# A change to a kernel

A Trainium2 kernel in Tile. Each change is traced through the code before it is run; then its result is given, and at the end why.

## The inputs

From the reference program:

~~~python
D_MODEL = 1024
BATCH = 1
SEQ = 512
DEPTH = 1
N_META = 16
D_MIX = D_MODEL
GLA_HEADS = 4
GLA_DK = D_MIX // 4 // GLA_HEADS
GLA_DV = D_MIX // 2 // GLA_HEADS
GLA_RANK = 16
GLA_TAU = 16.0
GLA_CHUNK = 64
GLA_PAD = GLA_CHUNK - N_META
SWA_HEADS = 8
SWA_KV_HEADS = 2
SWA_GROUP = SWA_HEADS // SWA_KV_HEADS
SWA_HD = D_MIX // 2 // SWA_HEADS
SWA_WINDOW = 128
SWA_BLOCK = 128
ROPE_DIM = SWA_HD // 4
ROPE_THETA = 500000.0
D_FF = 4 * D_MODEL
EPS = 1e-5
IN_SIZES = (GLA_HEADS * GLA_DK,
            GLA_HEADS * GLA_DK,
            GLA_HEADS * GLA_DV,
            GLA_HEADS * GLA_DV,
            GLA_RANK,
            SWA_HEADS * SWA_HD,
            SWA_KV_HEADS * SWA_HD,
            SWA_KV_HEADS * SWA_HD)
D_IN = sum(IN_SIZES)
CHUNK = 64
Q_BLOCK = 128
EPS_2 = 1e-6
DA_HEADS = 8
DA_HEAD_DIM = 64
DA_WIDTH = DA_HEADS * 2 * DA_HEAD_DIM
ROPE_THETA_2 = 10000.0
ML_HEADS = 4
ML_WIDTH = D_MODEL
ML_HEAD_DIM = ML_WIDTH // ML_HEADS
CONV_WIDTH = 4
D_FF_2 = 2816
def setup_inputs(seed=0):
    out = dict(first_inputs(seed))
    for name, value in second_inputs(seed + 1).items():
        if name != "x":
            out[name + "_2"] = value
    return out
def setup_inputs(seed=0):
    import zlib
    import numpy as np
    out = dict(_drawn_inputs(seed))
    spreads = {}
    factors = {'norm_mix_w': 2.874,
     'gla_norm_w': 5.855,
     'sinks': 64.0,
     'norm_ff_w': 3.049,
     'lambda_q1_2': 23.524,
     'lambda_k1_2': 64.0,
     'lambda_q2_2': 4.304,
     'lambda_k2_2': 2.802,
     'g_subln_2': 4.623,
     'conv_b_2': 8.0,
     'ml_skip_2': 8.0,
     'g_mlnorm_2': 7.05,
     'g_ff2_2': 3.032}
    for name, (base, spread) in spreads.items():
        noise = np.random.default_rng([zlib.crc32(name.encode()), seed]).standard_normal(out[name].shape)
        drawn = base * np.exp(spread * noise) if base else spread * noise
        out[name] = __import__('jax').numpy.asarray(drawn.astype(out[name].dtype))
    for name, factor in factors.items():
        out[name] = (out[name] * factor).astype(out[name].dtype)
    return out
~~~

## The kernel

This version passes the check below. Parts that the changes do not touch are left out, as marked.

~~~python
# ... lines 1 to 3 stand in the diff
import concourse.tile as tile
from concourse import mybir
F32 = mybir.dt.float32
F32R = mybir.dt.float32r
I32 = mybir.dt.int32
U8 = mybir.dt.uint8
BF16 = mybir.dt.bfloat16
AF = mybir.ActivationFunctionType
ALU = mybir.AluOpType
AX = mybir.AxisListType
PSUM = bass.MemoryType.PSUM
P = 128
T = 512
D = 1024
KT = D // P
NB = T // P
NMETA = 16
NEG = -1.0e30
EPS1 = 1e-5
EPS2 = 1e-6
# ... lines 24 to 31 stand in the diff
    x = (np.cos(np.pi * (np.arange(n) + 0.5) / n) + 1) / 2
    c = np.polynomial.chebyshev.Chebyshev.fit(x, np.log1p(x) / x, 8, domain=[0, 1])
    p = c.convert(kind=np.polynomial.Polynomial)
    return [float(v) for v in p.coef]
class Kern:
    def __init__(self, tc, I, O, ctx):
        self.tc, self.nc, self.I, self.O = tc, tc.nc, I, O
        self.ctx = ctx
        ep = ctx.enter_context
        self.cst = ep(tc.tile_pool(name="cst", bufs=1))
        self.wp = ep(tc.tile_pool(name="wp", bufs=3))
# ... lines 43 to 49 stand in the diff
        if name in self.O:
            if ap.dtype != F32:
                ap = ap.bitcast(F32)
            self.nc.sync.dma_start(out=self.O[name], in_=ap)
    def load_consts(self):
        nc, c, I = self.nc, self.cst, self.I
# ... lines 56 to 64 left out
        nc.scalar.activation(out=self.sm.tile([P, 1], F32, name="warm", tag="warm", bufs=1), in_=self.ones[:, 0:1], func=AF.Copy)
# ... lines 66 to 69 left out
        nc, wp = self.nc, self.wp
        raw = wp.tile([P, KT, P], F32, name="raw", tag="raw", bufs=3)
        wh, wl = dst or (wp.tile([P, KT, P], F32R, name=t, tag=t, bufs=3) for t in ("wh", "wl"))
# ... lines 73 to 83 left out
    def mm3(self, ps, wh, wl, xh, xl, nk=KT, order=None):
        mm = self.nc.tensor.matmul
# ... lines 86 to 90 left out
    def mm3k(self, ps, ah, al, bh, bl, k, last=KT - 1):
        mm = self.nc.tensor.matmul
        mm(ps, lhsT=al, rhs=bh, start=(k == 0), stop=False)
        mm(ps, lhsT=ah, rhs=bl, start=False, stop=False)
        mm(ps, lhsT=ah, rhs=bh, start=False, stop=(k == last))
    def tok_major(self, name, i0, xh, xl, extra=None):
        ps = [self.mmps() for _ in range(NB)]
        for k2 in range(4):
            wh, wl = self.wtile(name, i0 + k2)
            wh, wl = (w.rearrange("p (a b) m -> p a (b m)", a=2) for w in (wh, wl))
            for j in range(NB):
                s = slice(j * P, (j + 1) * P)
                for kk in range(2):
                    k = 2 * k2 + kk
                    self.mm3k(ps[j], xh[:, k, s], xl[:, k, s], wh[:, kk], wl[:, kk], k)
            if extra:
                for kk in range(2):
# ... lines 108 to 122 stand in the diff
        return self.bank("at")
    def gemm(self, name, i, xh, xl, nk=KT, order=None, w=None):
        wh, wl = w or self.wtile(name, i, nk)
        ps = self.mmps()
        self.mm3(ps, wh, wl, xh, xl, nk, order)
        return ps
    def rsqrt(self, out, x, scale, eps):
# ... lines 130 to 133 left out
        nc.vector.tensor_scalar(out=v, in0=x, scalar1=scale, scalar2=eps, op0=ALU.mult, op1=ALU.add)
        nc.vector.tensor_scalar(out=t.bitcast(I32), in0=v.bitcast(I32), scalar1=1, scalar2=None, op0=ALU.arith_shift_right)
        nc.vector.tensor_scalar(out=out.bitcast(I32), in0=t.bitcast(I32), scalar1=-1.0, scalar2=float(0x5F3759DF), op0=ALU.mult, op1=ALU.add)
# ... lines 137 to 140 left out
    def ssq_add(self, st, src, k, scale=None):
# ... lines 142 to 147 left out
        sq = self.wk.tile([P, T], F32, name="sq", tag="sq")[:, :n]
# ... lines 149 to 154 left out
        ps = self.atps()
# ... lines 156 to 161 left out
    def bcast(self, rcol):
        nc = self.nc
        nb = rcol.shape[-1]
        dg = self.wk.tile([P, NB, P], F32, name="dg", tag="dg", bufs=1)[:, :nb]
        nc.vector.tensor_tensor(out=dg, in0=self.ident.unsqueeze(1).to_broadcast([P, nb, P]),
                                in1=rcol.unsqueeze(2).to_broadcast([P, nb, P]), op=ALU.mult)
        ps = self.atps()[:, :nb * P]
        nc.tensor.matmul(ps, lhsT=self.ones, rhs=dg.rearrange("p a b -> p (a b)"), start=True, stop=True)
        return ps
    def block1(self):
        nc, tc = self.nc, self.tc
        ld = nc.scalar.dma_start
        I = self.I
        mm = nc.tensor.matmul
        act = nc.scalar.activation
        V = nc.vector
# ... lines 178 to 180 left out
        with tc.tile_pool(name="a1", bufs=1) as ap:
            self.attention1(ap)
        self.rpe = ExitStack()
        self.res = self.rpe.enter_context(tc.tile_pool(name="rp", bufs=1)).tile([P, KT, T], F32, name="res")
        res = self.res
        for k in range(0, KT, 2):
            nc.sync.dma_start(out=res[:, k:k + 2], in_=I["xT"][:, k:k + 2])
# ... lines 188 to 203 stand in the diff
        rp = self.bcast(rc)
        R = self.wk.tile([P, T], F32, name="R", tag="R", bufs=1)
        act(out=R, in_=rp, func=AF.Copy)
        with tc.tile_pool(name="hid", bufs=1) as hp:
            t0 = 0
            for ci, ch in enumerate(FF1_CH):
                hh = []
                for t in range(ch):
                    ps = self.gemm("w_ff1", t0 + t, vh, vl)
                    r = self.wk.tile([P, T], F32, name="r1", tag="e1")
                    V.scalar_tensor_tensor(out=r, in0=ps, scalar=0.0, in1=R, op0=ALU.max, op1=ALU.mult)
                    h = hp.tile([P, T], F32R, name="hh", tag="hh", bufs=11)
# ... lines 216 to 218 left out
                    hh.append((h, l))
                    self.ada_step(t % 2)
                for m in range(KT):
                    wh, wl = self.wtile(f"w_ff2_{ci}", m, ch)
                    ps = self.mmps()
                    for k, (h, l) in enumerate(hh):
                        self.mm3k(ps, wh[:, k], wl[:, k], h, l, k, ch - 1)
                    V.tensor_tensor(out=res[:, m], in0=ps, in1=res[:, m], op=ALU.add)
# ... lines 227 to 233 left out
    def ada_start(self, pool):
        nc = self.nc
        self.adp = pool
        self.mods = self.cst.tile([P, 72], F32, name="mods")
        self.sh, self.G = [None] * 3, [None] * 3
        self.ada_i = 0
# ... lines 240 to 247 stand in the diff
            i = self.ada_i
            if i >= 72:
# ... lines 250 to 253 left out
            ins = nc.vector.tensor_tensor_reduce(out=j, in0=w, in1=self.cb, scale=0.5, scalar=self.vec("b_ada_2", 72)[:, i:i + 1],
                                                 op0=ALU.mult, op1=ALU.add, accum_out=self.mods[:, i:i + 1])
            self.tc.keep_in_program_order(ins)
            self.ada_i += 1
    def ada_gain(self, i):
        V, c = self.nc.vector, self.cst
        mod = lambda j: self.mods[:, 8 * j:8 * j + 8]
        assert self.ada_i >= 24 * i + 16
        self.sh[i] = mod(3 * i)
        g = self.G[i] = c.tile([P, KT], F32, name=f"G{i}")
        V.scalar_tensor_tensor(out=g, in0=mod(3 * i + 1), scalar=1.0, in1=self.vec(("g_ff1_2", "g_mix_2", "g_ff2_2")[i]), op0=ALU.add, op1=ALU.mult)
# ... lines 265 to 285 left out
    def boundary_scales(self):
        V = self.nc.vector
        sm = self.sm
        r1 = sm.tile([P, NB], F32, name="rc", tag="rc")
        self.rsqrt(r1, self.col_sums(self.acc1), 1.0 / D, EPS1)
        s2 = sm.tile([P, NB], F32, name="s2", tag="s2")
        V.tensor_tensor(out=s2, in0=self.col_sums(self.acc2), in1=r1, op=ALU.mult)
        V.tensor_tensor(out=s2, in0=s2, in1=r1, op=ALU.mult)
        r2 = sm.tile([P, NB], F32, name="r2", tag="r2")
        self.rsqrt(r2, s2, 1.0 / D, EPS2)
        V.tensor_tensor(out=r2, in0=r2, in1=r1, op=ALU.mult)
        return r2, r1
    def norm_scale(self, st):
        ps = self.col_sums(st)
# ... lines 300 to 307 left out
        nc, V = self.nc, self.nc.vector
        if j == 0:
            self.pb = self.sm.tile([P, 8], F32, name="pb", tag="pb")
        raw = self.wp.tile([P, KT, P], F32, name="raw", tag="raw", bufs=3)
        nc.sync.dma_start(out=raw.rearrange("p k m -> p (k m)"), in_=self.I[name][j])
        a = self.wk.tile([P, P], F32, name="pa", tag="pa")
        V.tensor_scalar(out=a, in0=raw[:, 0], scalar1=self.sh[i][:, 0:1], scalar2=None, op0=ALU.mult)
# ... lines 315 to 318 left out
        V.tensor_copy(out=self.pb[:, j:j + 1], in_=pb[:, 0:1])
# ... lines 320 to 325 left out
        V, act = self.nc.vector, self.nc.scalar.activation
# ... lines 327 to 332 left out
    def ffn(self, n, i, scale, pre, u, each, ada=None, final=False):
        nc, V, act, mm = self.nc, self.nc.vector, self.nc.scalar.activation, self.nc.tensor.matmul
        res, wgu, wd = self.res, f"wgu{n}", f"wd{n}"
        with self.tc.tile_pool(name=f"hid_{n}", bufs=1) as hp:
            gt = None
            t0 = 0
            for ci, ch in enumerate(FFN_CH):
                hh = []
                def hidden(r):
                    h = hp.tile([P, T], F32R, name="hh", tag="hh", bufs=10)
# ... lines 343 to 345 left out
                for t in range(ch):
                    if ci == 0 and t < NPRE:
# ... lines 348 to 353 left out
                        pg, pu = ps[2 * t], ps[2 * t + 1]
                        bg, bu = pb[:, 2 * t:2 * t + 1], pb[:, 2 * t + 1:2 * t + 2]
                        r = self.wk.tile([P, T], F32, name="sg", tag="e1")
                        r2 = self.wk.tile([P, T], F32, name="su", tag="e2")
# ... lines 358 to 366 left out
                    pg = self.gemm(wgu, 2 * (t0 + t), *u)
# ... lines 368 to 383 left out
                if final and ci == len(FFN_CH) - 1:
                    ws = []
                    for c in range(2):
                        cs = slice(c * T // 2, (c + 1) * T // 2)
# ... lines 388 to 410 left out
    def block2(self):
        nc, tc, I = self.nc, self.tc, self.I
        V, act = nc.vector, nc.scalar.activation
        A, B = (self.uh, self.ul), (self.vh, self.vl)
# ... lines 415 to 424 left out
        self.ffn(1, 0, self.boundary_scales, A, B, each, ada=True)
# ... lines 426 to 432 left out
        self.ue = ExitStack()
        B = self.second_set()
# ... lines 435 to 460 left out
    def mix(self, scale, pre):
        nc, tc, I = self.nc, self.tc, self.I
        V, act, mm, tr = nc.vector, nc.scalar.activation, nc.tensor.matmul, nc.tensor.transpose
# ... lines 464 to 468 left out
        ps = [self.gemm("w_g", j, *pre) for j in range(4)]
        self.modulate(1, Rp, (self.uh, self.ul))
        pb2 = self.sm.tile([P, 8], F32, name="pb2", tag="pb")
        V.tensor_scalar(out=pb2[:, :4], in0=pb[:, :4], scalar1=0.5, scalar2=None, op0=ALU.mult)
# ... lines 473 to 481 left out
        with tc.tile_pool(name="g4", bufs=1) as g4:
# ... lines 483 to 495 left out
            with tc.tile_pool(name="m1", bufs=1) as m1:
# ... lines 497 to 503 left out
                pg = self.bank("pg")
                prev = None
                for h in range(4):
                    cur = self.ml_conv(h, m1, cw)
                    if prev:
                        self.ml_gate_in(h - 1, prev, cgs, pg)
# ... lines 510 to 512 left out
                self.ml_gate_in(3, prev, cgs, pg)
            rj.close()
            with tc.tile_pool(name="m1g", bufs=1) as m1:
                X, rest = self.ml_gates(m1, pg)
                self.va.append(self.va_half(0))
# ... lines 518 to 524 stand in the diff
                gm = self.sm.tile([P, 16], F32, name="gm", tag="gm", bufs=1)
                V.tensor_scalar(out=gm[:, :8], in0=self.vec("g_mlnorm_2"), scalar1=0.5, scalar2=None, op0=ALU.mult)
                V.tensor_scalar(out=gm[:, 8:], in0=self.vec("ml_skip_2"), scalar1=0.5, scalar2=None, op0=ALU.mult)
                for h in range(4):
                    self.ml_head(h, m2, mkT, gm, cols, em)
            self.ya = []
            with tc.tile_pool(name="d", bufs=1) as dp:
                cs = unit()
                c2, s2 = cs[:, :T], cs[:, T:2 * T]
                nc.scalar.dma_start(out=c2, in_=I["cos2"])
# ... lines 535 to 541 stand in the diff
                        qk.append(self.diff_qk(h + 2, c2, s2, True))
# ... lines 543 to 549 stand in the diff
                    for j, nm, y in ((1, "w_pb", self.yb), (0, "w_pa", self.ya)):
                        tg = mg.tile([P, T], F32, name="tg", tag="tg", bufs=6)
# ... lines 552 to 556 left out
                        t = self.wk.tile([P, T], F32, name="mt", tag=f"e{j + 1}")
                        V.scalar_tensor_tensor(out=t, in0=tg, scalar=1.0, in1=ps, op0=ALU.add, op1=ALU.mult)
                        r.append(t)
                    V.tensor_tensor(out=r[0], in0=r[0], in1=r[1], op=ALU.add)
                    act(out=self.uh[:, m], in_=r[0], func=AF.Copy, scale=0.5)
# ... lines 562 to 575 left out
    def ml_conv(self, h, m1, cw):
        nc, V, act = self.nc, self.nc.vector, self.nc.scalar.activation
# ... lines 578 to 582 left out
        for i in range(2):
# ... lines 584 to 590 left out
            th = self.wk.tile([P, T], F32, name="cth", tag="e2")
# ... lines 592 to 597 left out
    def gate_weights(self, h):
# ... lines 599 to 605 left out
        ps = self.mmps()
# ... lines 607 to 619 left out
        pt = self.atps()
# ... lines 621 to 623 left out
    def ml_qkv(self, h, xs):
        nc, V, act = self.nc, self.nc.vector, self.nc.scalar.activation
# ... lines 626 to 628 left out
        half = lambda t: t.rearrange("p (a b) -> p a b", a=2)[:, :, :T]
# ... lines 630 to 632 left out
        for which, dst in enumerate((q, k)):
# ... lines 634 to 658 left out
    def ml_gates(self, m1, pg):
        nc, V, act, mm, tr = self.nc, self.nc.vector, self.nc.scalar.activation, self.nc.tensor.matmul, self.nc.tensor.transpose
# ... lines 661 to 669 left out
        V.scalar_tensor_tensor(out=p, in0=fz, scalar=0.0, in1=p, op0=ALU.min, op1=ALU.subtract)
# ... lines 671 to 678 left out
        V.tensor_tensor(out=X[0:4], in0=ig, in1=bb, op=ALU.subtract)
# ... lines 680 to 685 left out
        def rest():
            pt = self.atps()
# ... lines 688 to 692 left out
            em = sm.tile([P, NB, 4], F32, name="em", tag="em_", bufs=1)
# ... lines 694 to 715 left out
    def ml_head(self, h, m2, mkT, gm, cols, em):
        nc, V, act, mm, tr = self.nc, self.nc.vector, self.nc.scalar.activation, self.nc.tensor.matmul, self.nc.tensor.transpose
        sm = self.sm
        q, k, v = self.q[h], self.k[h], self.v[h]
        W = m2.tile([P, 10, P], F32, name="W", tag="W", bufs=2)
        nc.sync.dma_start(out=W.rearrange("p a b -> p (a b)"), in_=self.rows[h:h + 1].to_broadcast([P, 10 * P]))
        sc = []
# ... lines 723 to 730 left out
            s = m2.tile([P, n], F32, name="sc", tag=f"sc{j}", bufs=1)
# ... lines 732 to 734 left out
        for i in range(NB):
            pn = self.bank("pn")
# ... lines 737 to 744 left out
        V.scalar_tensor_tensor(out=r, in0=den, scalar=-1.0, in1=den, op0=ALU.mult, op1=ALU.max)
        V.tensor_tensor(out=r, in0=r, in1=em[:, :, h], op=ALU.max)
        V.reciprocal(out=r, in_=r)
        ss = sm.tile([P, NB], F32, name="ss", tag="ss")
        jk = self.wk.tile([P, T], F32, name="sq", tag="sq")
# ... lines 750 to 753 left out
        V.tensor_tensor(out=rs, in0=rs, in1=r, op=ALU.mult)
        for i in range(NB):
            V.tensor_scalar(out=nt[:, i, :256], in0=nt[:, i, :256], scalar1=rs[:, i:i + 1], scalar2=None, op0=ALU.mult)
        for f in range(2):
            m = 2 * h + f
            po = self.gemm("w_op", m, self.uh, self.ul)
            th = self.wk.tile([P, T], F32, name="oth", tag="e2")
# ... lines 761 to 763 left out
            pt = self.bank("pt")
# ... lines 765 to 775 left out
        act, V = self.nc.scalar.activation, self.nc.vector
        ps = self.tok_major("w_va", 4 * i, self.uh, self.ul)
# ... lines 778 to 788 left out
        nc, V, act = self.nc, self.nc.vector, self.nc.scalar.activation
# ... lines 790 to 796 left out
        V.tensor_tensor(out=s[:, 2:3], in0=s[:, 1:2], in1=s[:, 0:1], op=ALU.subtract)
        V.tensor_scalar(out=s[:, 2:3], in0=s[:, 2:3], scalar1=-0.2, scalar2=None, op0=ALU.add)
        V.tensor_scalar(out=s[:, 3:4], in0=self.vec("g_subln_2", 1), scalar1=0.8, scalar2=None, op0=ALU.mult)
        return s[:, 2:3], s[:, 3:4]
    def diff_qk(self, h, c2, s2, gate=False):
        nc, V = self.nc, self.nc.vector
# ... lines 803 to 819 left out
    def diff_head(self, h, dp, qk, va, nlam, g8):
        nc, V, act, mm, tr = self.nc, self.nc.vector, self.nc.scalar.activation, self.nc.tensor.matmul, self.nc.tensor.transpose
        sm = self.sm
        q, k = qk
        vv = va[h // 4]
        dv = slice((h % 4) * P, (h % 4 + 1) * P)
        Z = sm.tile([P, NB, 2], F32, name="dZ", tag="dZ")
        rz = sm.tile([P, NB, 2], F32, name="drz", tag="drz")
        po = self.bank("po")
        ss = sm.tile([P, NB], F32, name="ss", tag="ss")
        jk = self.wk.tile([P, T], F32, name="sq", tag="sq")
        for i in (2, 3, 1, 0):
# ... lines 832 to 838 stand in the diff
            V.memset(ps[0:64, :, n - 64:n], NEG)
            V.reduce_max(out=mx, in_=ps[:, :, :n], axis=AX.X)
            V.tensor_scalar(out=mx, in0=mx, scalar1=-0.125, scalar2=None, op0=ALU.mult)
            for c in range(2):
                p = dp.tile([P, T], F32, name=f"p{c}", tag=f"p{c}", bufs=2)
                act(out=p[:, :n], in_=ps[:, c, :n], func=AF.Exp, scale=0.125, bias=mx[:, c:c + 1], accum_out=Z[:, i, c:c + 1])
                pp.append(p)
            V.reciprocal(out=rz[:, i], in_=Z[:, i])
            cf = sm.tile([P, 1], F32, name="cf", tag="cf", bufs=4)
            V.scalar_tensor_tensor(out=cf, in0=rz[:, i, 1:2], scalar=nlam, in1=Z[:, i, 0:1], op0=ALU.mult, op1=ALU.mult)
            V.scalar_tensor_tensor(out=pp[0][:, :n], in0=pp[1][:, :n], scalar=cf, in1=pp[0][:, :n], op0=ALU.mult, op1=ALU.add)
            pt = self.bank("pt")
            for j in range(i + 1):
                tr(pt[:, j * P:(j + 1) * P], pp[0][:, j * P:(j + 1) * P], self.ident)
# ... lines 853 to 864 left out
        V.tensor_tensor(out=rs, in0=rs, in1=rz[:, :, 0], op=ALU.mult)
        on = dp.tile([P, NB, P], F32, name="on", tag="on", bufs=1)
        V.tensor_tensor(out=on, in0=po.rearrange("p (a b) -> p a b", a=NB), in1=rs.unsqueeze(2).to_broadcast([P, NB, P]), op=ALU.mult)
        pt = self.bank("pt")
# ... lines 869 to 872 left out
        act(out=yh, in_=pt, func=AF.Copy, scale=g8)
        V.scalar_tensor_tensor(out=yl, in0=pt, scalar=g8, in1=yh.bitcast(F32), op0=ALU.mult, op1=ALU.subtract)
# ... lines 875 to 877 left out
    def attention1(self, ap):
        nc, I = self.nc, self.I
        mm, act, V = nc.tensor.matmul, nc.scalar.activation, nc.vector
        tr = nc.tensor.transpose
        uh, ul = self.uh, self.ul
        sm, wk = self.sm, self.wk
        ld = nc.sync.dma_start
        def const(name, dt=F32, pool=ap):
# ... lines 886 to 902 stand in the diff
        for k2 in range(4):
            if k2 == 1:
                nc.sync.dma_start(out=mt, in_=I["metaT"])
            nc.sync.dma_start(out=x[:, 2 * k2], in_=I["xT"][:, 2 * k2])
            wh, wl = self.wtile("wA", k2, pieces=1 + (k2 == 0))
            nc.sync.dma_start(out=x[:, 2 * k2 + 1], in_=I["xT"][:, 2 * k2 + 1])
            wh, wl = (w.rearrange("p (a b) m -> p a (b m)", a=2) for w in (wh, wl))
            if k2 == 1:
                V.tensor_tensor(out=mw, in0=mt, in1=wn.unsqueeze(2).to_broadcast([P, KT, NMETA]), op=ALU.mult)
                self.split(mh, ml, mw)
            for kk in range(2):
                k = 2 * k2 + kk
                act(out=uh[:, k], in_=x[:, k], func=AF.Copy, scale=wn[:, k:k + 1])
                V.scalar_tensor_tensor(out=ul[:, k], in0=x[:, k], scalar=wn[:, k:k + 1], in1=uh[:, k].bitcast(F32), op0=ALU.mult, op1=ALU.subtract)
                fs = lambda i: slice(i * P, (i + 1) * P)
# ... lines 918 to 932 left out
        self.ident = ident = self.cst.tile([P, P], F32, name="ident")
# ... lines 934 to 940 left out
        lvl = ap.tile([P, 7, P], U8, name="lvl")
# ... lines 942 to 944 left out
        for i in range(4):
            ps = psA[i]
            if i == 0:
# ... lines 948 to 958 left out
                pm = self.atps()
                for k in range(KT):
                    mm(pm[:NMETA, 0:1], lhsT=msq[:, k], rhs=self.ones[:, 0:1], start=(k == 0), stop=(k == KT - 1))
                rm = sm.tile([P, 1], F32, name="rm", tag="rm")
                self.rsqrt(rm[:NMETA], pm[:NMETA, 0:1], 1.0 / D, EPS1)
                gkT = ap.tile([P, 2, T], F32, name="gkT")
                gqT = ap.tile([P, 2, T], F32, name="gqT")
                kT = ap.tile([P, NMETA + T], F32, name="kT")
                svT = bp.tile([P, T], F32, name="svT")
            if i < 2:
                V.tensor_tensor(out=gkT[:, i], in0=ps, in1=R, op=ALU.mult)
# ... lines 970 to 973 left out
        pm = pmA
# ... lines 975 to 981 stand in the diff
        sb = rope_m[:, 8:16].unsqueeze(1).to_broadcast([NMETA, 2, 8])
        t1 = ap.tile([NMETA, 2, 8], F32, name="t1")
        t2 = ap.tile([NMETA, 2, 8], F32, name="t2")
        for lo, hi, op in ((0, 8, ALU.subtract), (8, 0, ALU.add)):
            V.tensor_tensor(out=t1, in0=kk[:, :, lo:lo + 8], in1=cb, op=ALU.mult)
            V.tensor_tensor(out=t2, in0=kk[:, :, hi:hi + 8], in1=sb, op=ALU.mult)
            V.tensor_tensor(out=kmv[:, :, lo:lo + 8], in0=t1, in1=t2, op=op)
        pt = self.atps()
        tr(pt[:, :NMETA], km, ident[:NMETA, :NMETA])
        V.tensor_copy(out=kT[:, :NMETA], in_=pt[:, :NMETA])
        self.dump("kT", kT)
        raw = bp.tile([P, KT, 16], F32, name="lr_f")
# ... lines 994 to 1001 left out
        V.tensor_tensor(out=lrT[:16, NMETA:], in0=pl[:16], in1=R[:16], op=ALU.mult)
# ... lines 1003 to 1006 left out
        pt = self.atps()
        tr(pt[:16, :NMETA], lrm, ident[:NMETA, :NMETA])
        V.tensor_copy(out=lrT[:16, :NMETA], in_=pt[:16, :NMETA])
# ... lines 1010 to 1014 left out
        for j in range(2):
            pz = self.atps()
# ... lines 1017 to 1019 left out
            s = slice(2 * j, 2 * j + 2)
            self.logsig_split(pz, gh[:, s].rearrange("p a b -> p (a b)"), gl[:, s].rearrange("p a b -> p (a b)"))
        raw = bp.tile([P, 7, P], F32, name="lvl_f")
        ld(out=raw, in_=I["lvl"])
        V.tensor_copy(out=lvl, in_=raw)
        raw = bp.tile([P, 9, P], F32, name="dmat_f")
        ld(out=raw, in_=I["dmat"])
        act(out=dmat, in_=raw, func=AF.Copy)
        for i in range(2):
            ps = self.gemm("w_gq", i, uh, ul)
            V.scalar_tensor_tensor(out=gqT[:, i], in0=ps, scalar=0.125, in1=R, op0=ALU.mult, op1=ALU.mult)
        gv = ap.tile([P, NB, T], F32, name="gv")
        pm = self.atps()
# ... lines 1033 to 1039 stand in the diff
        for j in range(NB):
            tr(pt[:, j * P:(j + 1) * P], svT[:, j * P:(j + 1) * P], ident)
        svt = ap.tile([P, NB, P], F32, name="svt")
        act(out=svt.rearrange("p a b -> p (a b)"), in_=pt, func=AF.Copy)
        kW = ap.tile([P, 2, NMETA + 2 * P], F32, name="kW")
        for n in (2, 3):
            nc.gpsimd.tensor_copy(out=kW[:, n - 2, :NMETA], in_=kT[:, :NMETA])
            nc.gpsimd.tensor_copy(out=kW[:, n - 2, NMETA:], in_=kT[:, NMETA + (n - 1) * P:NMETA + (n + 1) * P])
# ... lines 1048 to 1056 stand in the diff
        gate = lambda *cc: self.gla_gate(cc, gv, sr, wn05)
        S = self.gla_meta(ap, a2, dmat, gh, gl, mA, gvm)
        V.tensor_scalar(out=cosR, in0=cosR, scalar1=0.125, scalar2=None, op0=ALU.mult)
        V.tensor_scalar(out=sinR, in0=sinR, scalar1=0.125, scalar2=None, op0=ALU.mult)
# ... lines 1061 to 1064 left out
        def rgate(i):
            ps = self.gemm("w_gr", i, uh, ul)
            rr = wk.tile([P, T], F32, name="rr", tag="e1")
            th = wk.tile([P, T], F32, name="th", tag="e2")
            V.tensor_tensor(out=rr, in0=ps, in1=R, op=ALU.mult)
            act(out=th, in_=rr, func=AF.Tanh, scale=0.5)
            V.scalar_tensor_tensor(out=sr[:, i], in0=th, scalar=1.0, in1=rr, op0=ALU.add, op1=ALU.mult)
# ... lines 1072 to 1095 left out
        V, act = self.nc.vector, self.nc.scalar.activation
# ... lines 1097 to 1102 left out
        V.scalar_tensor_tensor(out=p, in0=z, scalar=0.0, in1=p, op0=ALU.min, op1=ALU.subtract)
# ... lines 1104 to 1110 left out
    def rope1(self, out, ps, cosR, sinR, pool):
# ... lines 1112 to 1120 left out
        V.tensor_tensor(out=out, in0=out, in1=ts, op=ALU.add)
    def state_ps(self, ktok, v, kp):
        ps = self.bank("ga")
        for ft in range(2):
            self.nc.tensor.matmul(ps[:, ft * 256:(ft + 1) * 256], lhsT=ktok[:, ft * P:(ft + 1) * P], rhs=v[:, ft * 256:(ft + 1) * 256], start=True, stop=True)
        return ps
    def gla_meta(self, ap, a2, dmat, gh, gl, mA, gvm):
        nc, V = self.nc, self.nc.vector
        pe = self.bank("ga")
        d = dmat[:NMETA, 8, :]
        dm = ap.tile([NMETA, NMETA], F32R, name="dm16")
# ... lines 1132 to 1138 stand in the diff
        self.S = [ap.tile([P, 2, 256], F32, name=f"S{i}") for i in range(2)]
        for t in self.S:
            nc.gpsimd.memset(t, 0.0)
        S = self.S[0]
        for ft in range(2):
            for b in range(2):
                r, v = slice(64 * b, 64 * b + 64), slice(b * P, (b + 1) * P)
                V.tensor_copy(out=S[r, ft, v], in_=ps[r, ft * 256 + b * P:ft * 256 + (b + 1) * P])
        self.dump("S0", S)
        return S
    def gla_part1(self, c, a2, dmat, gh, gl, gkT, gqT, lvl):
        nc = self.nc
        V, act, mm, tr = nc.vector, nc.scalar.activation, nc.tensor.matmul, nc.tensor.transpose
        ident = self.ident
        cs = slice(c * P, (c + 1) * P)
        E = a2.tile([P, 2, 9, P], F32, name="E", tag="E")
        for ft in range(2):
            fs = slice(ft * P, (ft + 1) * P)
            for b in range(3):
                pe = self.bank("ga")
# ... lines 1159 to 1161 left out
                act(out=E[:, ft, 3 * b:3 * b + 3].rearrange("p a b -> p (a b)"), in_=pe[:, :384], func=AF.Exp, scale=1.0 / 16)
        dl = a2.tile([P, 2], F32, name="dl", tag="dl")
        V.tensor_copy(out=dl, in_=E[:, :, 7, P - 1])
# ... lines 1165 to 1202 stand in the diff
        V, act, mm, tr = nc.vector, nc.scalar.activation, nc.tensor.matmul, nc.tensor.transpose
        E, A, dl = part1
        po = self.bank("po")
        for ft in range(2):
# ... lines 1207 to 1213 stand in the diff
            for ft in range(2):
                tr(pk[:, ft * P:(ft + 1) * P], E[:, ft, 8], self.ident)
            kt = a2.tile([P, 256], F32, name="kt", tag="kt")
            act(out=kt, in_=pk[:, :256], func=AF.Copy)
            ps = self.state_ps(kt, gv[:, c], P)
            S2 = self.S[(c + 1) % 2]
            for ft in range(2):
                for b in range(2):
                    r, v = slice(64 * b, 64 * b + 64), slice(b * P, (b + 1) * P)
                    V.scalar_tensor_tensor(out=S2[r, ft, v], in0=S[r, ft, v], scalar=dl[r, ft:ft + 1], in1=ps[r, ft * 256 + b * P:ft * 256 + (b + 1) * P], op0=ALU.mult, op1=ALU.add)
        act(out=gv[:, c], in_=po, func=AF.Copy)
        return S2
    def gla_gate(self, cc, gv, sr, wn05):
# ... lines 1227 to 1230 left out
        for i, c in enumerate(cc):
            sq = self.wk.tile([P, T], F32, name="sq", tag="sq").rearrange("p (a b) -> p a b", a=4)
# ... lines 1233 to 1236 left out
        for i, c in enumerate(cc):
            cs = slice(c * P, (c + 1) * P)
            on = gv[:, c].rearrange("p (a b) -> p a b", a=4)
            V.tensor_tensor(out=on, in0=on, in1=rs[:, 4 * i:4 * i + 4].unsqueeze(2).to_broadcast([P, 4, P]), op=ALU.mult)
            pt = self.bank("pt")
# ... lines 1242 to 1246 left out
    def swa_block(self, n, ap, a2, kT, kW, qT, svt, mA, mask_w, sinks):
        nc = self.nc
        V, act, mm, tr = nc.vector, nc.scalar.activation, nc.tensor.matmul, nc.tensor.transpose
        ident = self.ident
        cs = slice(n * P, (n + 1) * P)
        W = NMETA + (P if n == 0 else 2 * P)
# ... lines 1253 to 1259 left out
        Z = self.sm.tile([P, 8], F32, name="Z", tag="Z")
        pg = []
        for g in range(2):
            p = a2.tile([P, 4, NMETA + 2 * P], F32, name="p", tag="p")
            pg.append(p)
            for a in range(4):
                i = g * 4 + a
                ps = self.bank("sw")
                mm(ps[:, :W], lhsT=qT[64 * g:64 * g + 64, a, cs], rhs=keys[64 * g:64 * g + 64, :W], start=True, stop=True)
                V.tensor_tensor_reduce(out=p[:, a, :W], in0=ps[:, :W], in1=mk[:, :W], scale=1.0, scalar=sinks[:, i:i + 1], op0=ALU.add, op1=ALU.max, accum_out=mx[:, i:i + 1])
            gs = slice(4 * g, 4 * g + 4)
            V.tensor_scalar(out=nmx[:, gs], in0=mx[:, gs], scalar1=-1.0, scalar2=None, op0=ALU.mult)
            for i in range(4 * g, 4 * g + 4):
                act(out=p[:, i % 4, :W], in_=p[:, i % 4, :W], func=AF.Exp, bias=nmx[:, i:i + 1], accum_out=Z[:, i:i + 1])
            es = self.sm.tile([P, 4], F32, name="es", tag="es")
            V.tensor_tensor(out=es, in0=sinks[:, gs], in1=mx[:, gs], op=ALU.subtract)
            act(out=es, in_=es, func=AF.Exp)
# ... lines 1277 to 1283 stand in the diff
            if n > 0:
                parts.append((svt[:, n - 1], P, NMETA))
            parts.append((mA[:, 384:512], NMETA, 0))
            for j, (v, nk, off) in enumerate(parts):
                pt = self.bank("pt")
                for a in range(4):
                    tr(pt[:nk, a * P:(a + 1) * P], pg[g][:, a, off:off + nk], ident)
                pT = a2.tile([P, T], F32, name="pT", tag="pT", bufs=2)
                (act if j != 1 else lambda out, in_, func: V.tensor_copy(out=out, in_=in_))(out=pT[:nk], in_=pt[:nk], func=AF.Copy)
                mm(po[64 * g:64 * g + 64], lhsT=v[:, 64 * g:64 * g + 64], rhs=pT[:nk], start=(j == 0), stop=(j == len(parts) - 1))
        o = qT[:, :, cs]
        V.tensor_copy(out=o, in_=po.rearrange("p (a t) -> p a t", a=4))
        return o
    def swa_out(self, n, o):
        cs = slice(n * P, (n + 1) * P)
# ... lines 1299 to 1372 left out
def layout(inp):
# ... lines 1374 to 1389 left out
    gq, gk, gv, gr, glr, sq, sk, sv = np.split(w, np.cumsum((256, 256, 512, 512, 16, 512, 128))[:], axis=1)
# ... lines 1391 to 1414 left out
    qa, ka, va, xm, op, ga, gb = np.split(a["w_in_2"][0], 7, axis=1)
# ... lines 1416 to 1425 left out
    pair = lambda w: np.ascontiguousarray(w.reshape(2, 2, P, 512).transpose(0, 2, 1, 3).reshape(2, P, D))
# ... lines 1427 to 1432 left out
def kernel(**inputs):
    import concourse.bacc as bacc
    from concourse.bass_utils import run_bass_kernel_spmd
    ins = layout(inputs)
# ... lines 1437 to 1444 left out
~~~

## The check

Each version is built for the chip and then run in the instruction-level simulator with its race detector on. The run must end, and the outputs must be finite and agree with the reference within bounds. A version can fail by a data race, a semaphore race, a deadlock, NaN or inf, wrong values, a read of memory that it has not written, or a refusal by the build. The simulator fills memory that was never written with NaN and refuses most reads of bytes that still belong to an earlier tile. Tile gives a tile its slot at its first write; tiles of one tag take their slots in the order in which the code first writes them, while other ready work may be reordered; a deadlock over slots is found when the kernel is built.

## Change 1, to the kernel above

~~~diff
--- before.py
+++ after.py
@@ -1,3 +1,4 @@
+import itertools
 import numpy as np
 from contextlib import ExitStack
 import concourse.bass as bass
@@ -24,8 +25,14 @@
 FF1_CH = (8, 8, 8, 8)
 FFN_CH = (8, 7, 7)
 NPRE = 2
-LG = 1
-PLAN = "q0 q1 q2 q3 p0 p1 g0 s0 p2 g1 s1 p3 g2 s2 g3 s3 r0 r1 r2 r3 o0 o1 o2 o3 t01 t23"
+PS_A = dict(mm="01", ga="23", sw="4", pt="56", po="7")
+MM5, AT2, PG1 = "01234", "56", "7"
+PS_M = dict(mm="01", sc="456", pn="27", pt="3")
+PS_D = dict(mm="01", pt="3", po="2")
+MM6, AT6 = "014567", "23"
+LG = 2
+NQD = 2
+PLAN = "q0 q1 p0 q3 p1 q2 g0 s0 s2 p2 g1 s1 p3 r3 g2 r2 g3 s3 r0 r1 o0 o1 o2 o3 t01 t23"
 LOG1P = None
 def log1p_coefs():
     n = 200
@@ -43,7 +50,8 @@
         self.sm = ep(tc.tile_pool(name="sm", bufs=2))
         self.wk = ep(tc.tile_pool(name="wk", bufs=2))
         self.dr = ep(tc.tile_pool(name="dr", bufs=1, space=bass.MemoryType.DRAM))
-        self.pse = None
+        self.roles = None
+        self.outer = ep(tc.tile_pool(name="pso", bufs=1, space=PSUM))
         ctx.callback(lambda: self.pse.close())
         self.load_consts()
     def dump(self, name, ap):
@@ -108,15 +116,20 @@
                     k = 2 * k2 + kk
                     self.mm3k(extra[2][:NMETA], extra[0][:, k], extra[1][:, k], wh[:, kk], wl[:, kk], k)
         return ps
-    def psum(self, **bufs):
-        assert sum(bufs.values()) <= 8
-        if self.pse:
-            self.pse.close()
-        self.pse = ExitStack()
-        self.bufs = bufs
-        self.ps = self.pse.enter_context(self.tc.tile_pool(name="ps", bufs=1, space=PSUM))
+    def psum(self, pairs=False, **banks):
+        if not self.roles or self.pairs != pairs:
+            if self.roles:
+                self.pse.close()
+            self.pse = ExitStack()
+            self.inner = self.pse.enter_context(self.tc.tile_pool(name="psi", bufs=1, space=PSUM))
+        self.pairs = pairs
+        self.roles = {k: itertools.cycle(v) for k, v in banks.items()}
+        self.bufs = {k: len(v) for k, v in banks.items()}
     def bank(self, role):
-        return self.ps.tile([P, T], F32, name=role, tag=role, bufs=self.bufs[role])
+        b = next(self.roles[role])
+        return (self.outer if b in "0123" else self.inner).tile([P, T], F32, name=role, tag="b" + b)
+    def bank2(self, role):
+        return self.inner.tile([P, 2, T], F32, name=role, tag="p" + next(self.roles[role]))
     def mmps(self):
         return self.bank("mm")
     def atps(self):
@@ -188,16 +201,17 @@
         wf = self.vec("norm_ff_w")
         self.ue = ExitStack()
         self.vh, self.vl = vh, vl = self.second_set()
-        self.ada_start(self.ue.enter_context(tc.tile_pool(name="ada", bufs=1)))
         acc = {}
         for m in range(KT):
             if m == len(self.w_out_ps):
-                self.psum(mm=5, at=2, pg=1)
+                self.psum(mm=MM5, at=AT2, pg=PG1)
             ps = self.w_out_ps[m] if m < len(self.w_out_ps) else self.gemm("w_out", m, uh, ul)
             V.tensor_tensor(out=res[:, m], in0=ps, in1=res[:, m], op=ALU.add)
             act(out=vh[:, m], in_=res[:, m], func=AF.Copy, scale=wf[:, m:m + 1])
             V.scalar_tensor_tensor(out=vl[:, m], in0=res[:, m], scalar=wf[:, m:m + 1], in1=vh[:, m].bitcast(F32), op0=ALU.mult, op1=ALU.subtract)
             self.ssq_add(acc, res[:, m], m)
+            if m == 7:
+                self.ada_start(self.ue.enter_context(tc.tile_pool(name="ada", bufs=1)))
         self.dump("h1", res)
         rc = self.sm.tile([P, NB], F32, name="rc", tag="rc")
         self.rsqrt(rc, self.col_sums(acc), 1.0 / D, EPS1)
@@ -240,8 +254,9 @@
         self.cb = pool.tile([P, D], F32, name="cb", bufs=1)
         nc.scalar.dma_start(out=self.cb, in_=self.I["c_row"].to_broadcast([P, D]))
         th = pool.tile([P, D], F32, name="cth", tag="adaw", bufs=2)
-        nc.scalar.activation(out=th, in_=self.cb, func=AF.Tanh, scale=0.5)
-        nc.vector.scalar_tensor_tensor(out=self.cb, in0=th, scalar=1.0, in1=self.cb, op0=ALU.add, op1=ALU.mult)
+        for ins in (nc.scalar.activation(out=th, in_=self.cb, func=AF.Tanh, scale=0.5),
+                    nc.vector.scalar_tensor_tensor(out=self.cb, in0=th, scalar=1.0, in1=self.cb, op0=ALU.add, op1=ALU.mult)):
+            self.tc.keep_in_program_order(ins)
     def ada_step(self, n=1):
         nc = self.nc
         for _ in range(n):
@@ -518,7 +533,7 @@
                 cols, em = rest()
                 self.va.append(self.va_half(1))
             self.yb = []
-            self.psum(mm=2, sc=3, pn=2, pt=1)
+            self.psum(**PS_M)
             with tc.tile_pool(name="m2", bufs=1) as m2:
                 mkT = m2.tile([P, P], F32, name="maskT")
                 nc.scalar.dma_start(out=mkT, in_=I["maskT"])
@@ -535,7 +550,7 @@
                 nc.scalar.dma_start(out=s2, in_=I["sin2"])
                 nlam, g8 = self.diff_lambda(dp)
                 qk = [self.diff_qk(0, c2, s2), self.diff_qk(1, c2, s2)]
-                self.psum(mm=2, sc=4, pt=1, po=1)
+                self.psum(pairs=True, sc="45", **PS_D)
                 for h in range(8):
                     self.diff_head(h, dp, qk[h], self.va, nlam, g8)
                     if h + 2 < 8:
@@ -543,7 +558,7 @@
                     else:
                         self.gate_tile(1)
                 self.gate_tile(16)
-            self.psum(mm=6, at=2)
+            self.psum(mm=MM6, at=AT6)
             with tc.tile_pool(name="mg", bufs=1) as mg:
                 for m in range(KT):
                     r = []
@@ -832,7 +847,7 @@
             n = (i + 1) * P
             mx = sm.tile([P, 2], F32, name="dmx", tag="dmx", bufs=4)
             pp = []
-            ps = self.ps.tile([P, 2, T], F32, name="sc", tag="sc", bufs=2)
+            ps = self.bank2("sc")
             for c in range(2):
                 r = slice(64 * c, 64 * c + 64)
                 mm(ps[:, c, :n], lhsT=q[r, i * P:(i + 1) * P], rhs=k[r, :n], start=True, stop=True)
@@ -886,17 +901,17 @@
             t = pool.tile(list(I[name].shape), dt, name="c_" + name)
             ld(out=t, in_=I[name])
             return t
-        self.psum(mm=5, at=3)
+        self.psum(mm="01234", at="567")
         sinks = self.vec("sinks", 8)
         wn = self.vec("norm_mix_w")
         mh = ap.tile([P, KT, NMETA], F32R, name="mh")
         ml = ap.tile([P, KT, NMETA], F32R, name="ml")
-        msq = ap.tile([P, KT, NMETA], F32, name="msq")
         acc = {}
         stk = ExitStack()
         bp = stk.enter_context(self.tc.tile_pool(name="bp", bufs=1))
         x = bp.tile([P, KT, T], F32, name="x")
         mt = bp.tile([P, KT, NMETA], F32, name="mt")
+        msq = bp.tile([P, KT, NMETA], F32, name="msq")
         mw = bp.tile([P, KT, NMETA], F32, name="mw")
         psA = [self.mmps() for _ in range(4)]
         pmA = self.atps()
@@ -975,7 +990,7 @@
         mA = ap.tile([NMETA, T], F32, name="mA")
         act(out=mA, in_=pm[:NMETA], func=AF.Copy, scale=rm[:NMETA])
         kk = mA[:, 256:384].rearrange("p (g d) -> p g d", g=2)
-        km = ap.tile([NMETA, P], F32, name="km")
+        km = bp.tile([NMETA, P], F32, name="km")
         kmv = km.rearrange("p (g d) -> p g d", g=2)
         V.tensor_copy(out=km, in_=mA[:, 256:384])
         cb = rope_m[:, 0:8].unsqueeze(1).to_broadcast([NMETA, 2, 8])
@@ -1033,7 +1048,7 @@
         psB = self.tok_major("wB", 0, uh, ul, (mh, ml, pm))
         for j in range(NB):
             act(out=gv[:, j], in_=psB[j], func=AF.Copy, scale=rc[:, j:j + 1])
-        gvm = ap.tile([NMETA, T], F32, name="gvm")
+        gvm = wk.tile([P, NB, P], F32, name="gvm", tag="dg", bufs=1).rearrange("p a b -> p (a b)")[:NMETA]
         act(out=gvm, in_=pm[:NMETA], func=AF.Copy, scale=rm[:NMETA])
         self.dump("gv", gv)
         pt = self.atps()
@@ -1048,9 +1063,16 @@
         stk.close()
         a2 = stk.enter_context(self.tc.tile_pool(name="a2", bufs=2))
         sr = ap.tile([P, NB, T], F32, name="sr")
-        self.psum(mm=2, ga=2, sw=1, pt=2, po=1)
+        self.psum(**PS_A)
         p1 = lambda c: self.gla_part1(c, a2, dmat, gh, gl, gkT, gqT, lvl)
         sw = lambda c: self.swa_block(c, ap, a2, kT, kW, qT, svt, mA, mask_w, sinks)
+        self.qd = [ap.tile([P, 2, 2, 64], F32, name=f"qd{i}") for i in range(NQD)]
+        for t in self.qd:
+            nc.gpsimd.memset(t, 0.0)
+        self.pair = ap.tile([P, 2], F32, name="pair")
+        nc.gpsimd.memset(self.pair, 0.0)
+        for b in range(2):
+            nc.gpsimd.memset(self.pair[64 * b:64 * b + 64, b:b + 1], 1.0)
         wn05 = ap.tile([P, 1], F32, name="wn05")
         V.tensor_scalar(out=wn05, in0=self.vec("gla_norm_w", 1), scalar1=0.5, scalar2=None, op0=ALU.mult)
         go = lambda c, e, S: self.gla_out(c, a2, e, gv, S)
@@ -1132,7 +1154,7 @@
         nc.scalar.activation(out=dm, in_=self.tril_strict16, func=AF.Copy)
         nc.tensor.matmul(pe[:NMETA, :256], lhsT=dm, rhs=gl[:NMETA, NB], start=True, stop=False)
         nc.tensor.matmul(pe[:NMETA, :256], lhsT=dm, rhs=gh[:NMETA, NB], start=False, stop=True)
-        e = ap.tile([NMETA, 256], F32, name="em")
+        e = self.wk.tile([P, T], F32, name="em", tag="sq")[:NMETA, :256]
         nc.scalar.activation(out=e, in_=pe[:NMETA, :256], func=AF.Exp, scale=1.0 / 16)
         V.tensor_tensor(out=e, in0=e, in1=mA[:, :256], op=ALU.mult)
         ps = self.state_ps(e, gvm, NMETA)
@@ -1165,38 +1187,29 @@
         q, k = gqT[:, :, cs], gkT[:, :, cs]
         V.tensor_tensor(out=E[:, :, 7], in0=E[:, :, 7], in1=q, op=ALU.mult)
         V.tensor_tensor(out=E[:, :, 8], in0=E[:, :, 8], in1=k, op=ALU.mult)
+        A = a2.tile([P, 4, P], F32, name="A", tag="A")
+        pa = self.bank("ga")
+        qk = self.wk.tile([P, T], F32, name="qk", tag="sq")[:, :256].rearrange("p (f i) -> p f i", f=2)
+        V.tensor_tensor(out=qk, in0=q, in1=k, op=ALU.mult)
+        for ft in range(2):
+            mm(pa[:, 2 * ft:2 * ft + 2], lhsT=qk[:, ft], rhs=self.pair, start=True, stop=True)
+        V.tensor_tensor(out=A, in0=ident.unsqueeze(1).to_broadcast([P, 4, P]), in1=pa[:, :4].unsqueeze(2).to_broadcast([P, 4, P]), op=ALU.mult)
         for l in range(7):
             s = 64 >> l
-            ev = E[:, :, l].rearrange("p f (n h s) -> p f n h s", h=2, s=s)
-            for hh, src in ((0, k), (1, q)):
-                sv = src.rearrange("p f (n h s) -> p f n h s", h=2, s=s)[:, :, :, hh]
-                V.tensor_tensor(out=ev[:, :, :, hh], in0=ev[:, :, :, hh], in1=sv, op=ALU.mult)
-        A = a2.tile([P, 2, 256], F32, name="A", tag="A")
-        def gram(b, lhs, rhs):
-            pa = self.bank("ga")
+            half = lambda t, hh: t.rearrange("p f (n h s) -> p f n h s", h=2, s=s)[:, :, :, hh]
+            kk = half(E[:, :, l], 0)
+            V.tensor_tensor(out=kk, in0=kk, in1=half(k, 0), op=ALU.mult)
+            qd = self.qd[l % len(self.qd)]
+            for b in range(2):
+                r = slice(64 * b, 64 * b + 64)
+                V.tensor_tensor(out=qd[r, :, b].rearrange("p f (n s) -> p f n s", s=s), in0=half(E[r, :, l], 1), in1=half(q[r], 1), op=ALU.mult)
+            if l % LG == 0:
+                pa = self.bank("ga")
+            c0 = 256 * (l % LG)
             for ft in range(2):
-                mm(pa[:, ft * P:(ft + 1) * P], lhsT=lhs(64 * b, ft), rhs=rhs(64 * b, ft), start=True, stop=True)
-            return pa[:, :256].rearrange("p (f i) -> p f i", f=2)
-        Av = A.rearrange("p b (f i) -> p b f i", f=2)
-        for b in range(2):
-            pa = gram(b, lambda o, ft: gkT[o:o + 64, ft, cs], lambda o, ft: gqT[o:o + 64, ft, cs])
-            V.tensor_tensor(out=Av[:, b], in0=pa, in1=ident.unsqueeze(1).to_broadcast([P, 2, P]), op=ALU.mult)
-        for l0 in range(0, 7, LG):
-            ls = range(l0, min(l0 + LG, 7))
-            half = lambda t, l: t.rearrange("p (n h s) -> p n h s", h=2, s=64 >> l)[:, :, 1]
-            pa = [self.bank("ga") for b in range(2)]
-            for l in ls:
-                for ft in range(2):
-                    for b in range(2):
-                        o, c0 = 64 * b, 128 * (l - l0) + 64 * ft
-                        mm(pa[b][:, c0:c0 + 64], lhsT=E[o:o + 64, ft, l], rhs=half(E[o:o + 64, ft, l], l), start=True, stop=True)
-            for l in ls:
-                s = 64 >> l
-                for b in range(2):
-                    c0 = 128 * (l - l0)
-                    dst = Av[:, b].rearrange("p f (n h s) -> p f n h s", h=2, s=s)[:, :, :, 1]
-                    V.copy_predicated(dst, half(lvl[:, l], l).unsqueeze(1).to_broadcast([P, 2, 64 // s, s]),
-                                      pa[b][:, c0:c0 + 128].rearrange("p (f n s) -> p f n s", f=2, s=s))
+                mm(pa[:, c0 + ft * P:c0 + (ft + 1) * P], lhsT=E[:, ft, l], rhs=qd[:, ft].rearrange("p b i -> p (b i)"), start=True, stop=True)
+            V.copy_predicated(half(A, 1), half(lvl[:, l:l + 1], 1).to_broadcast([P, 4, 64 // s, s]),
+                              pa[:, c0:c0 + 256].rearrange("p (f n s) -> p f n s", f=4, s=s))
         return E, A, dl
     def gla_out(self, c, a2, part1, gv, S):
         nc = self.nc
@@ -1207,7 +1220,7 @@
             mm(po[:, ft * 256:(ft + 1) * 256], lhsT=E[:, ft, 7], rhs=S[:, ft], start=True, stop=False, skip_group_check=True)
             for b in range(2):
                 hs = slice((2 * ft + b) * P, (2 * ft + b + 1) * P)
-                mm(po[:, hs], lhsT=A[:, b, ft * P:(ft + 1) * P], rhs=gv[:, c, hs], start=False, stop=(b == 1), skip_group_check=True)
+                mm(po[:, hs], lhsT=A[:, 2 * ft + b], rhs=gv[:, c, hs], start=False, stop=(b == 1), skip_group_check=True)
         S2 = None
         if c < NB - 1:
             pk = self.bank("pt")
@@ -1277,7 +1290,10 @@
             V.tensor_tensor(out=Z[:, gs], in0=Z[:, gs], in1=es, op=ALU.add)
             V.reciprocal(out=Z[:, gs], in_=Z[:, gs])
             for i in range(4 * g, 4 * g + 4):
-                V.tensor_scalar(out=p[:, i % 4, :W], in0=p[:, i % 4, :W], scalar1=Z[:, i:i + 1], scalar2=None, op0=ALU.mult)
+                if i % 2:
+                    act(out=p[:, i % 4, :W], in_=p[:, i % 4, :W], func=AF.Copy, scale=Z[:, i:i + 1])
+                else:
+                    V.tensor_scalar(out=p[:, i % 4, :W], in0=p[:, i % 4, :W], scalar1=Z[:, i:i + 1], scalar2=None, op0=ALU.mult)
         po = self.bank("po")
         for g in range(2):
             parts = [(svt[:, n], P, W - P)]
~~~

### Trace

1. Hunks in the diff's order.
- `import itertools`; the dicts PS_A, PS_M, PS_D; strings MM5, AT2, PG1, MM6, AT6; LG=2, NQD=2, a new PLAN.
- `__init__`: `roles=None`, and an outer PSUM pool "pso".
- `psum`/`bank`/`bank2`: each role cycles through named banks, tag "b"+digit, one slot each; pairs use tags p4 and p5.
- block1: MM5 strings; `ada_start` moves to m == 7. `ada_start`: two instructions kept in program order.
- mix and `diff_head`: PS_M, PS_D, MM6, `bank2`.
- attention1: `mm="01234", at="567"`; `msq` and `km` move to `bp`; `gvm` goes to wk tag "dg"; PS_A; new `qd` and `pair`.
- `gla_meta`: `e` takes wk tag "sq". `gla_part1`: block-diagonal gram, A becomes [P,4,P]. `gla_out` indexes A anew. `swa_block`: odd heads scale on ScalarE.

2. PSUM space. `[P, T]` F32 is 512 × 4 = 2048 bytes, one bank. Outer tags b0 to b3 are four banks, and inner tags b4 to b7 four more. With `pairs=True` the inner pool holds p4 and p5, two banks each, again four. The sum is 8 either way.

3. Life of the pools. Does `psum` read an attribute too early? On the first call `not self.roles` is true, so `self.pairs` is not evaluated. The callback that closes `pse` is registered after "pso" is entered, so the inner pool closes first. Between PS_M and PS_D, then PS_D and MM6, `pairs` changes and the inner pool reopens. That is consistent.

4. The change in slot choice. The old `bank` used one tag per role with N slots, so a new tile could take whichever slot was free. The new `b = next(self.roles[role])` fixes the bank by turn, and tag "b"+b has one slot (pool `bufs=1`). A tile that lives long while its role turns once round now blocks its own bank. So for each role, which tile lives across a full turn?

5. Role mm in the first configuration: `psA = [self.mmps() for _ in range(4)]` takes b0 to b3, and `wA` accumulates in them. The next four-tile group, `psB`, comes after the psA readers in the loop over i and does not feed them. No cycle follows there.

6. Role at in the first configuration: cycle 5, 6, 7, created by the call just above. `pmA = self.atps()` takes b5. Its last printed reader comes well after: `pm = pmA`, then `act(out=mA, in_=pm[:NMETA], func=AF.Copy, scale=rm[:NMETA])`. Which `atps` calls lie between?

7. First, the token sums of squares. `acc = {}` is set before pmA, but the x loop that fills it comes after it. The helper region between `ssq_add` and `bcast` prints one `ps = self.atps()`. Block1 shows the use: `self.rsqrt(rc, self.col_sums(acc), 1.0 / D, EPS1)`. The call in attention1 stands in left-out lines; `rc[:, j:j+1]` is read at gv, so rc is formed there, presumably in the same way. It takes b6.

8. Second, R. `V.tensor_tensor(out=gkT[:, i], in0=ps, in1=R, op=ALU.mult)` needs R at i = 0. `bcast` has `ps = self.atps()[:, :nb * P]` and is the printed way from rc to R. No line printed between `pm = self.atps()` and the gkT write makes R, so R is made before pm. It takes b7.

9. Third, inside `if i == 0`: `pm = self.atps()`. The cycle has wrapped, so this is b5 again. It is written by `mm(pm[:NMETA, 0:1], lhsT=msq[:, k], ...)` and read by `self.rsqrt(rm[:NMETA], pm[:NMETA, 0:1], 1.0 / D, EPS1)`.

10. Does anything release pmA before that matmul? The matmul needs the only slot of tag b5, which is released when all accessors of pmA are done. One accessor is the mA activation, whose scale is `rm`. `rm` comes from `rsqrt`, which reads pm, and pm waits for the slot. The ring is pm → release of pmA → mA → rm → pm. Reordering other ready work cannot open it, since every link is a data or slot dependency. In the passing code `at=3` left the slots of the sums and the broadcast free for pm while pmA kept its own.

11. How much hangs on unseen lines? The count of exactly two calls between pmA and pm comes from steps 7 and 8. If the helper took more banks, the wrap would fall elsewhere, with the broadcast on b5, and pm could then proceed. The single printed `atps` line makes two the plain reading.

12. The moved tiles. `msq` and `km` in `bp` are last read at the rm matmuls and at `tr(pt[:, :NMETA], km, ...)`, both ahead of `stk.close()`. `gvm` on "dg" is written from `pm` after the R broadcast and read in `gla_meta`'s `state_ps`; the printed lines between show no `bcast`.

13. The gram. `qd` is zeroed whole, then `qd[r, :, b]` is written for rows 64b to 64b+63, so the off-diagonal halves stay zero. Each level writes 256 columns: l=0 at 0, l=1 at 256, l=6 at 0 of a new bank. The widest end is 512, one bank. Output column order is f, b, n, s, and f·b merges to 4 with strides 128 and 64, matching `f=4`. Both VectorE SBUF inputs start on partition 0 or both on 64, so the Trainium skill's page "VectorE: DVE Perf Modes" has no two-quadrant case here. The diagonal is `pair` summing q·k over each 64-row half, columns 2ft+b, which agrees with `A[:, 2 * ft + b]`.

14. `swa_block`: the ScalarE copy with a [P,1] scale is legal, in place, on SBUF. In `ada_start`, tanh writes `th` before the VectorE read, in order.

15. Forecast: the gram and the moved tiles look sound. The one fault is the at ring in attention1, where the fourth `atps` tile returns to the bank of pmA while pmA still waits for its result. It would hold on every schedule and is met at build, before any value is computed. The remaining doubt is the left-out count of at tiles.

Verdict before the run: it deadlocks (chance of passing: 10 in 100).

### Result

The version deadlocked.

~~~text
DeadlockException: Deadlock detected!
Tile at_350 (needed by I-351, InstMatmult from kernel.py::976) is waiting for a slot of tag 'b5' of pool 'psi' (bufs=1); all of that tag's slots are held by at_99.
Tile wh_713 (needed by I-716, InstActivation from kernel.py::90) is waiting for a slot of tag 'wh' (without tag= or offset=, a tile's tag is its name) of pool 'wp' (bufs=3); all of that tag's slots are held by wh_605, wh_641, wh_677.
Tile mm_602 (needed by I-622, InstMatmult from kernel.py::101) is waiting for a slot of tag 'b0' of pool 'pso' (bufs=1); all of that tag's slots are held by mm_440.
Tile raw_967 (needed by I-970, InstDMACopy from kernel.py::85) is waiting for a slot of tag 'raw' (without tag= or offset=, a tile's tag is its name) of pool 'wp' (bufs=3); all of that tag's slots are held by raw_712, raw_803, raw_844.
If the tiles on a line above must be live at the same time, raise bufs= for their tag or give some of them another tag.
  line 1456, in kernel: with tile.TileContext(nc) as tc:
~~~

## Trying a fix

Steps 9 and 10 found this: at_350 is `pm`, and at_99, which holds b5, is `pmA`. The wh, mm and raw lines are likely backlog. `pmA` needs a bank outside the at turn; role mm has b4 free after `psA`, keeping three at banks.

~~~diff
--- before.py
+++ after.py
@@ -915,5 +915,5 @@
         mw = bp.tile([P, KT, NMETA], F32, name="mw")
         psA = [self.mmps() for _ in range(4)]
-        pmA = self.atps()
+        pmA = self.mmps()
         for k2 in range(4):
             if k2 == 1:
~~~

`pmA` takes b4 after `psA` on b0 to b3, so the at turn has b5, b6 and b7 for the sums, the broadcast and `pm`; the ring is gone. The bank total stays eight. The new risk is that later mm tiles start at b0 and need `psA[0]` read, which likely needs only R. Left-out tiles that take the mm role, SBUF space, or a later rotation could still hide a fault, but none shows in print. Chance of passing: 77 in 100.

The patched version passed the check.

The run confirms that `pmA` on b4 ends the deadlock for the check; the patched version was not run on a chip. It cures the fault and keeps the change whole. It gives up one bank of the mm turn while `pmA` has readers left, and every later mm tile of this configuration moves on by one bank. That the `wh`, mm and `raw` waits were backlog rested on left-out lines; they vanished with the ring, which fits. No other printed place needs mending.

## Why change 1 failed

The rule is in the code and the message: one slot per tag, kept while its tile has readers left. Before the change, `at=3` was one tag of three slots, so `pm` could take either slot not held by `pmA`. No fixed turn led back to a slot whose release waited for `pm` itself.

On a chip. The build stops while the instructions are being ordered, so no program exists and nothing reaches a chip.

The trace in hindsight. The forecast was right. Steps 6 to 10 decided it and hold. Steps 7 and 8 rested on left-out lines for the two calls between ("presumably in the same way"), which step 11 admitted. A fourth `at` tile on b5 fits exactly two calls, and the blamed tag settles that doubt modulo three. Step 5's "No cycle follows there" stands beside a reported b0 wait of `mm_602` on `mm_440`. The blamed line 101 is the first matmul of `mm3k`, which `tok_major` runs, so `mm_602` is likely a tile of `psB`, while the call that made `mm_440` is not identified. The patched version leaves `mm="01234"` as it is, though `pmA` now takes a place in its turn, and it passes, so that wait was no ring of its own. The pass also agrees with steps 12 to 14 on the moved tiles, gram and scaling, since the patched version keeps those lines.

To carry over. When a shared tag of N slots becomes a fixed rotation of one-slot tags, count the calls between each long-lived tile's creation and its last access. Check whether a tile that returns to its bank feeds any access of the older tile, directly or through another wait.
